# A change to a kernel

A Trainium2 kernel in Tile. Each change is traced through the code before it is run; then its result is given, and at the end why.

## The inputs

From the reference program:

~~~python
D_MODEL = 1024
BATCH = 1
SEQ = 256
DEPTH = 2
N_A_LAYERS = DEPTH // 2
N_B_LAYERS = DEPTH - N_A_LAYERS
N_META = 16
EPS = 1e-6
NEG_INF = -1e30
D_FF = 2816
GLA_HEADS = 4
GLA_DK = D_MODEL // 2 // GLA_HEADS
GLA_DV = D_MODEL // GLA_HEADS
GLA_QK = GLA_HEADS * GLA_DK
GLA_V = GLA_HEADS * GLA_DV
GLA_RANK = 16
GLA_TAU = 16.0
GLA_IN = 2 * GLA_QK + 2 * GLA_V + GLA_RANK
CHUNK = 64
N_Q_HEADS = 16
N_KV_HEADS = 4
HEAD_DIM = 64
GROUP = N_Q_HEADS // N_KV_HEADS
WINDOW = 128
ROT_DIM = HEAD_DIM // 4
ROPE_THETA = 500000.0
DEPTH_2 = 1
HG_HEADS = 4
HG_DK = 128
HG_DV = 128
HG_KEY_WIDTH = HG_HEADS * HG_DK
HG_WIDTH = HG_HEADS * HG_DV
HG_CHUNK = 64
MB_HEADS = 8
MB_DH = 64
MB_WIDTH = MB_HEADS * MB_DH
MB_BLOCK = 256
MB_TOPK = 3
MB_QCHUNK = 16
REL_BUCKETS = 32
REL_MAX_DIST = 128
N_GROUPS = 4
EXPERTS_PER_GROUP = 8
N_EXPERTS = N_GROUPS * EXPERTS_PER_GROUP
TOP_K = 2
EXPERT_HIDDEN = 512
MOE_BLOCK = 128
DN_ALPHA = (2.0 * DEPTH_2) ** 0.25
DN_BETA = (8.0 * DEPTH_2) ** -0.25
def setup_inputs(seed=0):
    out = dict(first_inputs(seed))
    for name, value in second_inputs(seed + 1).items():
        if name != "x":
            out[name + "_2"] = value
    return out
def setup_inputs(seed=0):
    import zlib
    import numpy as np
    out = dict(_drawn_inputs(seed))
    spreads = {}
    factors = {'gla_norm': 2.706,
     'kv_norm': 3.182,
     'swa_sinks': 8.0,
     'b_in_2': 8.0,
     'lb_logits_2': 7.995,
     'hg_norm_g_2': 3.565,
     'rel_bias_2': 3.22,
     'b_group_2': 38.335,
     'b_expert_2': 24.197,
     'ln2_b_2': 2.809}
    for name, (base, spread) in spreads.items():
        noise = np.random.default_rng([zlib.crc32(name.encode()), seed]).standard_normal(out[name].shape)
        drawn = base * np.exp(spread * noise) if base else spread * noise
        out[name] = __import__('jax').numpy.asarray(drawn.astype(out[name].dtype))
    for name, factor in factors.items():
        out[name] = (out[name] * factor).astype(out[name].dtype)
    return out
~~~

## The kernel

This version passes the check below. Parts that the changes do not touch are left out, as marked.

~~~python
import math
from contextlib import ExitStack, contextmanager
import numpy as np
import concourse.bass as bass
import concourse.tile as tile
from concourse import mybir
F32 = mybir.dt.float32
F32R = mybir.dt.float32r
AF = mybir.ActivationFunctionType
ALU = mybir.AluOpType
AX = mybir.AxisListType.X
PSUM = bass.MemoryType.PSUM
P = 128
D = 1024
KT = D // P
NM = 16
S = 256
L = NM + S
DFF = 2816
NF = DFF // P
EPS = 1e-6
CH = 2048
HALF = 1024
NEG = -1e30
NE = 32
CAP = 64
ALPHA = 2.0 ** 0.25
CUTS = ((0, NM), (NM, P), (NM + P, P))
NATIVE_GU = (5,)
NATIVE_DN = ()
RAW2 = 6
XQ = 12
GATHER = {
    (0, 5): (0,), (0, 6): (1,), (1, 5): (2,), (2, 5): (3,),
    (3, 4): (4,), (3, 5): (5,), (3, 6): (6,), (3, 7): (7,),
}
class Weights:
    def __init__(self, raw, n):
        self.raw, self.n, self.parts = raw, n, {}
    def __call__(self, c, n):
        hi, lo = self.parts[c // HALF]
        c %= HALF
        return hi[:, c : c + n], lo[:, c : c + n]
class Net:
    def __init__(self, nc, tc, A, ctx):
        self.nc, self.tc, self.A, self.ctx = nc, tc, A, ctx
        self.V, self.TT = nc.vector, nc.vector.tensor_tensor
        self.stt, self.act = nc.vector.scalar_tensor_tensor, nc.scalar.activation
        self.mmul = nc.tensor.matmul
        self.c = {}
        pool = lambda name, bufs: ctx.enter_context(tc.tile_pool(name=name, bufs=bufs))
        self.const = pool("const", 1)
        self.raw = pool("raw", 5)
        self.whl = pool("whl", 4)
        self.yp = pool("yp", 1)
        self.rings, self.pairs, self.turn, self.half = [self.raw], [self.whl], 0, 0
    @contextmanager
    def dense_pools(self):
        with ExitStack() as st:
            pool = lambda **k: st.enter_context(self.tc.tile_pool(**k))
            self.xp = pool(name="xp", bufs=1)
            self.h = self.xp.tile([P, KT, L], F32, name="h")
            self.tmp = pool(name="tmp", bufs=2)
            self.pmm = pool(name="pmm", bufs=5, space=PSUM)
            self.pax = pool(name="pax", bufs=3, space=PSUM)
            self.xh = self.xp.tile([P, KT, L], F32R, name="xh")
            self.xl = self.xp.tile([P, KT, L], F32R, name="xl")
            yield
    def consts(self, pool, names):
        for k in names:
            ap = self.A[k]
            shape = list(ap.shape)
            if k.startswith("mask_b"):
                n = shape[1] * shape[2]
                raw = self.raw.tile([P, CH], F32, tag="raw", name="raw_mask")[:, :n]
                self.nc.gpsimd.dma_start(raw, ap)
                t = pool.tile(shape, mybir.dt.uint8, name="c_" + k)
                self.V.tensor_copy(t, raw.rearrange("p (l t) -> p l t", t=P))
            else:
                t = pool.tile(shape, F32, name="c_" + k)
                self.nc.gpsimd.dma_start(t, ap)
            self.c[k] = t
    def mm(self, name="mm"):
        return self.pmm.tile([P, 512], F32, tag="mm", name=name)
    def ax(self, name="ax"):
        return self.pax.tile([P, 512], F32, tag="ax", name=name)
    def t(self, n, bufs=7):
        return self.tmp.tile([P, L], F32, tag="t", name="t", bufs=bufs)[:, :n]
    def work(self, n, tag):
        return self.tmp.tile([P, L], F32, tag=tag, name=tag)[:, :n]
    def ln_exp(self, after):
        with self.tc.issue_after(after.ins):
            self.nc.scalar.preload_act_table_set("natural_log_exp_and_others")
    def split(self, hi, lo, src):
        self.nc.scalar.copy(hi, src)
        self.TT(lo, src, hi.bitcast(F32), op=ALU.subtract)
    def load(self, ap, n=CH, start=True):
        ring = self.rings[self.turn % len(self.rings)]
        self.turn += 1
        raw = ring.tile([P, CH], F32, tag="raw", name="raw")
        if start:
            self.nc.sync.dma_start(raw[:, :n], ap)
        return Weights(raw, n)
    def split_weights(self, w, native=()):
        for i, c in enumerate(range(0, w.n, HALF)):
            if i in native:
                continue
            e = min(HALF, w.n - c)
            ring = self.pairs[self.half % len(self.pairs)]
            self.half += 1
            hi = ring.tile([P, HALF], F32R, tag="whi", name="whi")
            lo = ring.tile([P, HALF], F32R, tag="wlo", name="wlo")
            self.split(hi[:, :e], lo[:, :e], w.raw[:, c : c + e])
            w.parts[i] = (hi, lo)
        return w
    def weights(self, ap, n, native=()):
        return self.split_weights(self.load(ap, n), native)
    def mm3(self, ps, w, x, start, stop):
        self.mmul(ps, w[0], x[0], start=start, stop=False)
        self.mmul(ps, w[0], x[1], start=False, stop=False)
        self.mmul(ps, w[1], x[0], start=False, stop=stop)
    def rstd(self, parts, T, n, eps_tile, tag="rstd"):
        ps = self.ax("ps_sum")[:, :T]
# ... lines 124 to 126 left out
        self.act(s, ps, AF.Ln, bias=eps_tile, scale=1.0 / n)
# ... lines 128 to 136 left out
    def square(self, src, T):
        sq = self.t(T)
        self.act(sq, src, AF.Square)
        return sq
    def add_sq(self, acc, src, T, first):
        if first:
            self.act(acc, src, AF.Square)
        else:
            sq = self.square(src, T)
            self.TT(acc, acc, sq, op=ALU.add)
    def linear(self, get, nk, ntile, x, T, evac, lead=False, first=None):
        ps = {}
        def step(w, i, m, k):
            if k == 0:
                ps[m] = self.mm()[:, :T]
            xk = (x[0][:, k, :T], x[1][:, k, :T])
            self.mm3(ps[m], w((k * 2 + i) * P, P), xk, k == 0, k == nk - 1)
            if k == nk - 1:
                if first and m == 0:
                    first()
                evac(m, ps[m])
        c = 0
        if lead:
            ws = [get(0), get(1)]
            for k in range(nk):
                for m in range(4):
                    step(ws[m // 2], m % 2, m, k)
            c = 2
        for c in range(c, ntile // 2):
# ... lines 166 to 184 left out
    def split_x(self, j, k, T):
        src = self.h[:, k, L - T :]
        hi, lo = self.xh[:, k, :T], self.xl[:, k, :T]
        if j is None:
            self.split(hi, lo, src)
            return
        g = self.gains[:, j, k : k + 1]
        self.act(hi, src, AF.Copy, scale=g)
        self.stt(lo, src, g, hi.bitcast(F32), op0=ALU.mult, op1=ALU.subtract)
    def sum_sq(self, T):
        acc = self.work(T, "acc")
        for k in range(KT):
            self.add_sq(acc, self.h[:, k, L - T :], T, k == 0)
        return acc
    def rstd_h(self, T, tag="rstd"):
        return self.rstd([self.sum_sq(T)], T, D, self.eps6, tag)
    def enter(self, j, T):
        for k in range(KT):
            self.split_x(j, k, T)
    def out_proj(self, W, nk, x, T, j, half, nxt, nT, lead=False):
        y = self.y
        acc = self.work(T, "acc")
        last = []
        def evac(m, ps):
            if m < KT - 1:
                self.add_sq(acc, ps, T, m == 0)
            else:
                last.append(self.square(ps, T))
            ins = self.nc.scalar.copy(y[:, m, :T], ps)
            if m == KT - 3:
                self.ln_exp(ins)
# ... lines 216 to 218 left out
        else:
            nh = W.shape[0] // KT
            kk = nk // nh
            for m in range(KT):
# ... lines 223 to 229 left out
                evac(m, ps)
        r = self.rstd([acc] + last, T, D, self.eps6, tag="rstd2")
        gains = self.half_gains if half else self.gains
        for k in range(KT):
# ... lines 234 to 238 left out
    def ffn(self, T, layer, which, nxt, nT, r=None, between=None):
# ... lines 240 to 243 left out
        R = [r]
        def first():
            R[0] = self.rstd_h(T) if r is None else r
        with self.tc.tile_pool(name="ffn", bufs=1) as fp:
            fhi = fp.tile([P, NF, T], F32R, name="fhi")
            flo = fp.tile([P, NF, T], F32R, name="flo")
# ... lines 250 to 263 left out
            def get(c):
                if idx == 0 and c < 2:
                    return self.split_weights(self.early[c])
                return self.weights(A["w_ffn_in"][idx, c], CH)
# ... lines 268 to 273 left out
    def by_token(self, v, vM, vA, c0):
        pv = self.ax("pv")
        for n, (t0, tn) in enumerate(CUTS):
            self.nc.tensor.transpose(
                pv[:tn, n * P : n * P + P], v[:, t0 : t0 + tn], self.c["ident"]
            )
        self.nc.scalar.copy(vM[:, c0 : c0 + P], pv[:NM, :P])
        self.V.tensor_copy(
            vA[:, :, c0 : c0 + P], pv[:, P : 3 * P].rearrange("p (n c) -> p n c", n=2)
        )
    def gla(self):
# ... lines 285 to 287 left out
        R = []
        with self.tc.tile_pool(name="gla", bufs=1) as gp:
            sr = gp.tile([P, 8, T], F32, name="sr")
            for hd in range(4):
                qk = gp.tile([P, 2, T], F32, tag="qk", name="qk", bufs=2)
                vM = gp.tile([NM, 256], F32, tag="vM", name="vM", bufs=2)
                vA = gp.tile([P, 2, 256], F32, tag="vA", name="vA", bufs=2)
                def evac(m, ps):
                    if m < 2:
                        self.TT(qk[:, m], ps, R[0], op=ALU.mult)
                    else:
                        v = self.t(T)
                        self.TT(v, ps, R[0], op=ALU.mult)
                        self.by_token(v, vM, vA, (m - 2) * P)
# ... lines 302 to 307 left out
            def evac_r(m, ps):
                t = self.t(T)
                self.TT(t, ps, R[0], op=ALU.mult)
                self.act(sr[:, m], t, AF.Silu)
# ... lines 312 to 318 left out
    def gla_decay(self, gp, x, r):
        T = L
        wlr = self.raw.tile([P, CH], F32, tag="raw", name="wlr")[:, : KT * NM]
        self.nc.sync.dma_start(wlr, self.A["gla_w_lr"])
        lh = gp.tile([P, KT * NM], F32R, name="lh")
        ll = gp.tile([P, KT * NM], F32R, name="ll")
        self.split(lh, ll, wlr)
        ps = self.mm()[:NM, :T]
# ... lines 327 to 330 left out
        lr = gp.tile([NM + 1, T], F32, name="lr")
# ... lines 332 to 334 left out
        for n, (t0, tn) in enumerate(CUTS):
            z = self.ax("z")[:tn]
            self.mmul(z, lr[:, t0 : t0 + tn], self.c["gla_gate"], start=True, stop=True)
            a = gp.tile([P, 512], F32, tag="gabs", name="gabs", bufs=2)[:tn]
# ... lines 339 to 341 left out
            g = gp.tile([P, 512], F32, name=f"gk{n}")[:tn]
# ... lines 343 to 345 left out
    def gla_head(self, gp, hd, q, k, vM, vA, gk, ot):
        T, TT, stt, mmul, V = L, self.TT, self.stt, self.mmul, self.V
        hs = slice(hd * P, hd * P + P)
        w = lambda n, name: gp.tile([P, n], F32, tag=name, name=name, bufs=2)
# ... lines 350 to 359 left out
        def ex(o, i, c, s):
            bias = (ref if s < 0 else neg)[:, c : c + 1]
            self.act(o, i, AF.Exp, bias=bias, scale=s)
# ... lines 363 to 380 left out
        pm = self.ax("pm")[:NM, :T]
# ... lines 382 to 387 left out
        at, am = w(3 * P, "gat"), w(T, "gam")[:NM]
# ... lines 389 to 411 left out
    def rope(self, dsts, src, T, cos, sin):
        ps = self.ax("ps_rope")[:, :T]
        self.mmul(ps, self.c["rot"], src, start=True, stop=True)
        a = self.t(T)
        self.TT(a, ps, sin, op=ALU.mult)
        b = self.t(T)
        self.TT(b, src, cos, op=ALU.mult)
        for rows, dst in dsts:
            self.TT(dst, a[rows], b[rows], op=ALU.add)
    def shared_kv(self):
        T = L
        self.kz = self.blk.tile([P, 2, 2, L], F32, name="kz")
        self.vA = self.blk.tile([P, 2, 2 * P], F32, name="kvA")
        self.vM = self.blk.tile([NM, 2 * P], F32, name="kvM")
        self.nc.gpsimd.memset(self.kz, 0.0)
        R = []
        def evac(m, ps):
            t = self.t(T)
            self.TT(t, ps, R[0], op=ALU.mult)
            if m < 2:
                halves = [(slice(0, 64), 0), (slice(64, P), 1)]
                dst = [(rows, self.kz[rows, m, z]) for rows, z in halves]
                self.rope(dst, t, T, self.c["cos"], self.c["sin"])
            else:
                self.by_token(t, self.vM, self.vA, (m - 2) * P)
        get = lambda c: self.weights(self.A["w_kv"][c], CH)
        first = lambda: R.append(self.rstd_h(T))
        self.linear(get, KT, 4, (self.xh, self.xl), T, evac, lead=True, first=first)
        return R[0]
    def swa(self):
        nc, A, T = self.nc, self.A, S
        x = (self.xh, self.xl)
        R = []
        with self.tc.tile_pool(name="swa", bufs=1) as sp:
            q = sp.tile([P, 8, T], F32, name="sq")
            oh = sp.tile([P, 8, T], F32R, name="oh")
            ol = sp.tile([P, 8, T], F32R, name="ol")
# ... lines 449 to 451 left out
            def attend(u):
                self.swa_values(sp, po, oh, ol, *u)
            for p2 in range(2):
                def evac(m, ps):
                    t = self.t(T)
                    self.TT(t, ps, R[0], op=ALU.mult)
                    dst = [(slice(0, P), q[:, p2 * 4 + m])]
                    self.rope(dst, t, T, self.c["cos_q"], self.c["sin_q"])
# ... lines 460 to 468 left out
    def swa_scores(self, sp, q, p2, n, jj):
        nk = NM + (n + 1) * P
        mask = self.c["mask_swa%d" % n]
        s = sp.tile([P, 2, 2, L], F32, tag="ss", name="ss", bufs=3)
        st = sp.tile([P, 4, 4], F32, tag="sst", name="sst", bufs=3)
# ... lines 474 to 521 left out
    def swa_values(self, sp, po, oh, ol, p2, n, jj, s):
# ... lines 523 to 525 left out
        for i, (k0, kn) in enumerate(cuts):
# ... lines 527 to 533 left out
            st = sp.tile([P, 512], F32, tag="st", name="st", bufs=3)
# ... lines 535 to 549 left out
    def first_block(self):
        with self.tc.tile_pool(name="blk1", bufs=1) as self.blk:
# ... lines 552 to 563 left out
    def second_block_consts(self):
        self.consts(self.blk, [
            "b_in", "lb", "hg_norm",
        ])
        self.consts(self.attc, ["b_tok", "flip", "mask_b2"])
        self.consts(self.const, ["w_router", "b_router", "descend", "before", "iota"])
        lv = self.raw.tile([P, CH], F32, tag="raw", name="lv")[:, : 9 * P]
        self.nc.gpsimd.dma_start(lv, self.A["levels"])
        self.c["levels"] = self.attc.tile([P, 9 * P], F32R, name="levels")
        self.nc.scalar.copy(self.c["levels"], lv)
        self.wr = self.rel_bias_tiles()
    def rel_bias_tiles(self):
        nc = self.nc
        rb = self.attc.tile([33, 8], F32, name="rb")
        nc.vector.memset(rb, NEG)
        nc.gpsimd.dma_start(rb[:32], self.A["rel_bias"])
        hot = self.raw.tile([P, CH], F32, tag="raw", name="hot")[:33, :384]
        nc.gpsimd.dma_start(hot, self.A["buckets"])
        ps = self.ax("ps_rb")[:8, :384]
        nc.tensor.matmul(ps, rb, hot, start=True, stop=True)
        val = self.raw.tile([P, CH], F32, tag="raw", name="val")[:8, :384]
        nc.vector.tensor_copy(val, ps)
        scr = self.dram.tile([8, 384], F32, name="rb_scr")
        nc.gpsimd.dma_start(scr, val)
        wr = self.attc.tile([P, CH], F32, name="wr")
# ... lines 589 to 591 left out
    def rel_bias_flip(self, wr):
        nc = self.nc
        self.wt = self.attc.tile([P, 8, 256], F32, name="wt")
        wt = self.wt.rearrange("p h c -> p (h c)")
        for i in range(4):
            sl = slice(i * 512, i * 512 + 512)
            pf = self.ax("pf")
            nc.tensor.matmul(pf, self.c["flip"], wr[:, sl], start=True, stop=True)
            nc.vector.tensor_copy(wt[:, sl], pf)
    def lower_bound(self):
        V, TT, C = self.V, self.TT, self.c
        new = lambda n, name: self.blk.tile([P] + n, F32, name=name)
# ... lines 604 to 614 left out
    def mixers(self, right):
        nc, A, T = self.nc, self.A, S
        V, TT, stt, act, mmul = self.V, self.TT, self.stt, self.act, self.mmul
        C = self.c
        x = (self.xh, self.xl)
        bias = C["b_in"]
        nbias = self.blk.tile([P, 4], F32, name="nbias")
        V.tensor_scalar(nbias, bias[:, 4:8], -1.0, None, op0=ALU.mult)
        lb, oml = self.lower_bound()
        with self.tc.tile_pool(name="mix", bufs=1) as mp:
            def t_(n, name, dt=F32, tag=None):
                return mp.tile([P] + n, dt, tag=tag or name, name=name)
# ... lines 627 to 632 left out
            def silu(dst, src, b):
                s = self.t(T)
                act(s, src, AF.Sigmoid, bias=b)
                stt(dst, src, b, s, op0=ALU.add, op1=ALU.mult)
# ... lines 637 to 662 left out
            def lin(m0, m1, lead=False):
                get = lambda c: self.weights(A["w_in_2"][m0 // 2 + c], CH)
                ev = lambda m, ps: evac(m0 + m, ps)
                self.linear(get, KT, m1 - m0, x, T, ev, lead)
            def tok(dst, j):
                bb = C["b_tok"][:, j * 512 : j * 512 + 512]
                ev = lambda n, ps: TT(dst[:, n], ps, bb, op=ALU.add)
                self.linear_tok(A["w_tok_2"][j], x, ev)
            lin(4, 8, lead=True)
            lin(0, 4)
            ap = right.enter_context(self.tc.tile_pool(name="att", bufs=1, side="right"))
            at = ap.tile([P, 4, 3, P], F32, name="hat")
# ... lines 675 to 690 left out
            raw2 = self.tc.tile_pool(name="raw2", bufs=RAW2, side="right")
# ... lines 692 to 721 left out
            def product(w, n, kk):
                ts = slice(n * P, n * P + P)
                for j in range(2):
                    wh, wl = w(kk % 2 * D + j * 512, 512)
                    mmul(z[n][j], ch[:, kk, ts], wh, start=kk == 0, stop=False)
                    mmul(z[n][j], cl[:, kk, ts], wh, start=False, stop=False)
                    mmul(z[n][j], ch[:, kk, ts], wl, start=False, stop=kk == KT - 1)
# ... lines 729 to 742 left out
    def hgrn_scores(self, mp, at, hp, q, k, lfh, lfl):
        T = S
        V, TT, mmul, C = self.V, self.TT, self.mmul, self.c
        LV = C["levels"]
        hs = slice(2 * hp, 2 * hp + 2)
        for lv in range(9):
            if lv % 2 == 0 and lv < 8:
                exps = mp.tile([P, 2, 2, T], F32, tag="hex", name="hex", bufs=3)
# ... lines 751 to 796 left out
    def hgrn_out(self, at, vi, sg, o, oh, ol):
        T = S
# ... lines 799 to 814 left out
    def moba(self, mp, q, k, v, oh, ol):
        T = S
        V, mmul = self.V, self.mmul
        cols = (slice(0, P), slice(P, 3 * P))
        def scores(hd):
            hp, rows = hd // 2, slice(hd % 2 * 64, hd % 2 * 64 + 64)
            ps = self.ax("pms")
            both = mp.tile([P, 2, 512], F32, tag="hex", name="ms", bufs=3)
            s = both[:, 0, : 3 * P]
            st = mp.tile([P, 4], F32, tag="mst", name="mst", bufs=3)
# ... lines 825 to 843 left out
            for n, cs in enumerate(cols):
                V.tensor_scalar(s[:, cs], s[:, cs], st[:, 2 + n : 3 + n], None, op0=ALU.mult)
            return s, both[:, 1, : 3 * P]
        po = {}
        def values(hd, s, pT):
            hp, rows = hd // 2, slice(hd % 2 * 64, hd % 2 * 64 + 64)
            if hd % 2 == 0:
                po[0] = self.mm("pmo")[:, :T]
            pt = self.ax("pmt")[:, : 3 * P]
            for i in range(3):
                sl = slice(i * P, i * P + P)
                self.nc.tensor.transpose(pt[:, sl], s[:, sl], self.c["ident"])
            self.nc.scalar.copy(pT, pt)
            vs = slice(hd * 64, hd * 64 + 64)
            mmul(po[0][rows], v[:, 0, vs], pT[:, : 2 * P], start=True, stop=False)
            mmul(po[0][rows, P:], v[:, 1, vs], pT[:, 2 * P :], start=False, stop=True)
            if hd % 2:
                self.split(oh[:, hp], ol[:, hp], po[0])
        s = scores(0)
        for hd in range(8):
            nxt = scores(hd + 1) if hd < 7 else None
            values(hd, *s)
            s = nxt
    def layer_stats(self, pool, src):
        bs = pool.tile([P, 2, 6], F32, tag="bs", name="bs", bufs=2)
        for j in range(2):
            self.V.bn_stats(bs[:, j], src[j])
        mv = pool.tile([P, 2], F32, tag="mv", name="mv", bufs=2)
        self.V.bn_aggr(mv, bs)
        sd = pool.tile([P, 1], F32, tag="sd", name="sd", bufs=2)
        self.act(sd, mv[:, 1:2], AF.Sqrt, bias=self.eps5)
        self.V.reciprocal(sd, sd)
        return mv[:, 0:1], sd
    def normalise(self, dst, src, mean, r, g, b):
        self.stt(dst, src, mean, g, op0=ALU.subtract, op1=ALU.mult)
        self.stt(dst, dst, r, b, op0=ALU.mult, op1=ALU.add)
    def layer_norm_route(self, z, ln1):
        xt = self.yp.tile([P, 2, D], F32, tag="y", name="xt")
        xf = self.h
        with self.tc.tile_pool(name="rt", bufs=1, side="right") as rt:
# ... lines 884 to 904 left out
    def route(self, rt, pl):
# ... lines 906 to 908 left out
        C = self.c
        t_ = lambda n, name: rt.tile([P, 2] + n, F32, name=name)
# ... lines 911 to 915 left out
        def first_max(src, n, name):
            m = t_([1], name + "m")
            V.reduce_max(m, src, axis=AX)
            oh = t_([n], name + "o")
            TT(oh, src, bc(m, n), op=ALU.is_ge)
            i = t_([1], name + "i")
            order = C["descend"][:, :n].rearrange("p (o n) -> p o n", o=1)
            TT(oh, oh, order.broadcast_to([P, 2, n]), op=ALU.mult)
            V.reduce_max(i, oh, axis=AX)
            TT(oh, oh, bc(i, n), op=ALU.is_ge)
            return m, oh
# ... lines 927 to 939 left out
        small = lambda name, shape, dt=F32: self.const.tile([P] + shape, dt, name=name)
        rank, wgt = small("rank", [2, 32]), small("wgt", [2, 32])
        mmul = nc.tensor.matmul
# ... lines 943 to 955 left out
        )
        ts_(rank, rank, -1.0, None, op0=ALU.add)
        cm = rt.tile([P, 1], F32, name="cm")
        V.reduce_max(cm, pr[:, 64:96], axis=AX)
# ... lines 960 to 978 left out
    def pm(self, name):
        return self.pm_pool.tile([P, 512], F32, tag="pm", name=name)
    def moe(self, xt, rank, wgt, ci, out):
        nc, tc = self.nc, self.tc
        with ExitStack() as st:
            pool = lambda **k: st.enter_context(tc.tile_pool(reuse_waits="tile", **k))
            mo = pool(name="moe", bufs=1)
            self.rings, self.turn = [self.raw2] * RAW2 + [self.raw] * 5, 0
            self.pairs, self.half = [self.whl] * 4, 0
            pacc = pool(name="pacc", bufs=1, space=PSUM)
            self.pgu = pool(name="pgu", bufs=2, space=PSUM)
            self.pm_pool = pool(name="pm", bufs=2, space=PSUM)
            xth = mo.tile([P, 2, D], F32R, name="xth")
            xtl = mo.tile([P, 2, D], F32R, name="xtl")
            ln2 = mo.tile([P, 2, D], F32, name="ln2")
            nc.gpsimd.dma_start(ln2, self.A["ln2"])
            acc = [
                [pacc.tile([P, 512], F32, name=f"acc{n}{j}") for j in range(2)]
                for n in range(2)
            ]
            ml = dict(name="ml", bufs=1, reuse_waits="tile")
            ET = mybir.EngineType
            engines = {ET.PE, ET.Activation, ET.DVE}
            with tc.tile_pool(**ml) as ml, tc.manual_schedule(engines=engines):
                self.experts(ml, xt, xth, xtl, rank, wgt, acc)
            rv = nc.values_load(ci[0:1, 0:1])
            with tc.If(rv > CAP):
                self.overflow(xth, xtl, rank, wgt, acc)
            self.layer_norm_out(ln2, acc, out)
    def experts(self, ml, xt, xth, xtl, rank, wgt, acc):
        nc, A, C = self.nc, self.A, self.c
        V, TT, stt, mmul, act = self.V, self.TT, self.stt, self.mmul, self.act
        tile_ = lambda shape, tag, bufs=1, dt=F32: ml.tile(
# ... lines 1012 to 1015 left out
        sch, scl = (ml.tile([P, P], F32R, name=name) for name in ("sch", "scl"))
        self.split(sch, scl, self.scaled)
        fold = ml.tile([P, CAP], F32, name="fold")
        TT(fold, C["ident"][:, :CAP], C["ident"][:, CAP:], op=ALU.add)
        pieces = []
        for e in range(NE + 1):
            if e < NE:
                pieces += [("gu", e, k) for k in range(KT)]
            if e:
# ... lines 1025 to 1027 left out
        def loads():
            ring = len(self.rings)
            while len(chunks) < nchunk and (
                len(chunks) < ring or left[len(chunks) - ring] == 0
            ):
                kind, e, k = pieces[2 * len(chunks)]
                src = A["w_gu"] if kind == "gu" else A["w_dn"]
                chunks.append(self.load(src[e, k // 2]))
        def native(i):
            kind, _, k = pieces[i]
            return k in (NATIVE_GU if kind == "gu" else NATIVE_DN)
        def splits():
            while done["split"] < len(pieces) and done["live"] < len(self.pairs):
                i = done["split"]
                done["split"] += 1
                if native(i):
                    continue
                ring = self.pairs[self.half % len(self.pairs)]
                self.half += 1
                hi = ring.tile([P, HALF], F32R, tag="whi", name="whi")
                lo = ring.tile([P, HALF], F32R, tag="wlo", name="wlo")
                w = chunks[i // 2]
                self.split(hi, lo, w.raw[:, i % 2 * D : i % 2 * D + D])
                w.parts[i % 2] = (hi, lo)
                done["live"] += 1
                left[i // 2] -= 1
                loads()
        def product(i, pss, xs, first, last):
            w = chunks[i // 2]
            for j in range(2):
                sl = slice(j * 512, j * 512 + 512)
                if native(i):
                    wj = w.raw[:, i % 2 * D + j * 512 : i % 2 * D + j * 512 + 512]
                    mmul(pss[j], xs.bitcast(F32), wj, start=first, stop=last)
                else:
                    hi, lo = w.parts[i % 2]
                    mmul(pss[j], xs, hi[:, sl], start=first, stop=False)
                    mmul(pss[j], xs, lo[:, sl], start=False, stop=last)
            if native(i):
                left[i // 2] -= 1
            else:
                done["live"] -= 1
            loads()
            splits()
        G, xq = {}, {}
        def one_hot(q):
            es = slice(4 * q, 4 * q + 4)
            G[q] = tile_([P, 2, 4, 2, CAP], "G", 2, F32R)
            io = C["iota"].rearrange("p (o c) -> p o c", o=1).broadcast_to([P, 4, CAP])
            for z in range(2):
                for n in range(2):
                    col = rank[:, n, es].rearrange("p (e o) -> p e o", o=1)
                    col = col.broadcast_to([P, 4, CAP])
                    TT(G[q][:, n, :, z], io, col, op=ALU.is_equal)
        def gather(q, k):
            ps = self.pm("pg")
            for z, src in enumerate((xth, xtl)):
                for n in range(2):
                    pz = ps[:, z * 256 : z * 256 + 256]
                    xk = src[:, n, k * P : k * P + P]
                    mmul(pz, xk, G[q][:, n, :, 0], start=n == 0, stop=n == 1)
            return ps
        def gathered(q, k, ps, copy):
            xq[q, k] = tile_([P, 4, 2, CAP], "xq", XQ, F32R)
            copy(xq[q, k], ps.rearrange("p (z e c) -> p e z c", z=2, e=4))
        def gate_up(i, e, k, pss):
            xs = xq[e // 4, k][:, e % 4].rearrange("p z c -> p (z c)")
            product(i, pss, xs, k == 0, k == KT - 1)
        def copy_sums(pss):
            gs = tile_([P, 2, 512], "gs")
            for j in range(2):
                nc.scalar.copy(gs[:, j], pss[j])
            return gs
        def turn(gs):
            ps = self.pm("pht")
            for j in range(2):
                for k in range(4):
                    po = ps[:, (4 * j + k) * CAP : (4 * j + k + 1) * CAP]
                    mmul(po, gs[:, j, k * P : k * P + P], fold, start=True, stop=True)
            return ps
        def hidden(ps):
            sl = tile_([P, 4 * CAP], "sl")
            act(sl, ps[:, : 4 * CAP], AF.Silu)
            hid = tile_([P, 4 * CAP], "hid")
            TT(hid, sl, ps[:, 4 * CAP :], op=ALU.mult)
            return hid
        def hidden_split(hid):
            hT = tile_([P, 4, 2, CAP], "hT", 1, F32R)
            hv = hid.rearrange("p (k c) -> p k c", k=4)
            self.split(hT[:, :, 0], hT[:, :, 1], hv)
            return hT
        def slots(e):
            ps = self.pm("psT")
            ge = [
                G[e // 4][:, n, e % 4].rearrange("p z c -> p (z c)").bitcast(F32)
                for n in range(2)
            ]
            for n in range(2):
                nc.tensor.transpose(ps[:, n * P : n * P + P], ge[n], C["ident"])
            pw = ps[:, 2 * P : 2 * P + 1]
            for n in range(2):
                mmul(pw, ge[n], wgt[:, n, e : e + 1], start=n == 0, stop=n == 1)
            return ps
        def slots_copy(ps):
            sT = tile_([P, 2 * P], "sT", 1, F32R)
            nc.scalar.copy(sT, ps[:, : 2 * P])
            ws = tile_([P, 1], "ws")
            V.tensor_copy(ws, ps[:, 2 * P : 2 * P + 1])
            return sT, ws
        def down(i, k, py, hT):
            product(i, py, hT[:, k].rearrange("p z c -> p (z c)"), k == 0, k == 3)
        def weighted(py, ws):
            y = self.yp.tile([P, 2, 2, 512], F32R, tag="y", name="ye")
            for j in range(2):
                act(y[:, 0, j], py[j], AF.Copy, scale=ws)
                yh = y[:, 0, j].bitcast(F32)
                stt(y[:, 1, j], py[j], ws, yh, op0=ALU.mult, op1=ALU.subtract)
            return y
        def scatter(e, sT, y):
            for n in range(2):
                for j in range(2):
                    for z in range(2):
                        mmul(
                            acc[n][j],
                            sT[:, n * P : n * P + P],
                            y[:, z, j],
                            start=False,
                            stop=e == NE - 1 and z == 1,
                        )
        loads()
        splits()
        one_hot(0)
        for n in range(2):
            for j in range(2):
                cs = slice(j * 512, j * 512 + 512)
                for i, (s, x) in enumerate(((sch, xth), (sch, xtl), (scl, xth))):
                    mmul(acc[n][j], s, x[:, n, cs], start=i == 0, stop=False)
        pend = {}
        for k in range(2):
            pend[k] = gather(0, k)
        gs = sT = ws = y = None
        i = 0
        for e in range(-1, NE):
            nxt = e + 1
            q, x = divmod(nxt, 4)
            if nxt < NE:
                pss = [self.pgu.tile([P, 512], F32, tag="gu", name="gu") for _ in range(2)]
            for k in range(KT):
                if e < 0:
                    gathered(0, k, pend.pop(k), V.tensor_copy if k % 2 else nc.scalar.copy)
                if nxt < NE:
                    gate_up(i, nxt, k, pss)
                    i += 1
                if e < 0 and k + 2 < KT:
                    pend[k + 2] = gather(0, k + 2)
                for gq, gk, ps in pend.pop("gather", ()):
                    gathered(gq, gk, ps, nc.scalar.copy)
                if k == 3 and x == 0 and q + 1 < NE // 4:
                    one_hot(q + 1)
                if e >= 0:
                    if k == 1:
                        ph = turn(gs)
                    elif k == 2:
                        hid = hidden(ph)
                        if e:
                            scatter(e - 1, sT, y)
                    elif k == 3:
                        hT = hidden_split(hid)
                        pT = slots(e)
                    elif k == 4:
                        sT, ws = slots_copy(pT)
                if q + 1 < NE // 4:
                    for gk in GATHER.get((x, k), ()):
                        pend.setdefault("gather", []).append((q + 1, gk, gather(q + 1, gk)))
            for gq, gk, ps in pend.pop("gather", ()):
                gathered(gq, gk, ps, nc.scalar.copy)
            if nxt < NE:
                gs = copy_sums(pss)
            if e >= 0:
                py = [self.pm("py") for _ in range(2)]
                for k in range(4):
                    down(i, k, py, hT)
                    i += 1
                y = weighted(py, ws)
        scatter(NE - 1, sT, y)
    def layer_norm_out(self, ln2, acc, out):
        with self.tc.tile_pool(name="ln", bufs=1) as ln:
            for n in range(2):
                mean, r = self.layer_stats(ln, acc[n])
                v = ln.tile([P, D], F32, tag="v", name="v", bufs=2)
                for j in range(2):
                    cs = slice(j * 512, j * 512 + 512)
                    self.normalise(v[:, cs], acc[n][j], mean, r, ln2[:, 0, cs], ln2[:, 1, cs])
                    self.nc.sync.dma_start(out[n * P : n * P + P, cs], v[:, cs])
    def overflow(self, xth, xtl, rank, wgt, acc):
        nc, A, C = self.nc, self.A, self.c
        V, TT = nc.vector, nc.vector.tensor_tensor
        mmul = nc.tensor.matmul
        with ExitStack() as st:
            pool = lambda **k: st.enter_context(self.tc.tile_pool(**k))
            ov = pool(name="ov", bufs=1)
            dr = pool(name="ovd", bufs=1, space=bass.MemoryType.DRAM)
            over = ov.tile([P, 2, NE], F32, name="over")
            V.tensor_scalar(over, rank, CAP - 0.5, None, op0=ALU.is_ge)
            TT(over, over, wgt, op=ALU.mult)
            wT = ov.tile([NE, S], F32, name="wT")
            ps = self.pm("pw")
            for n in range(2):
                nc.tensor.transpose(ps[:NE, n * P : n * P + P], over[:, n], C["ident"])
            V.tensor_copy(wT, ps[:NE, :S])
            scr = dr.tile([NE, S], F32, name="w_scr")
            nc.sync.dma_start(scr, wT)
            x1 = ov.tile([P, KT, S], F32, name="x1")
            for k in range(KT):
                ps = self.pm("ox")[:, :S]
                for n in range(2):
                    for z, src in enumerate((xth, xtl)):
# ... lines 1245 to 1248 left out
            ya = ov.tile([P, KT, S], F32, name="ya")
            V.memset(ya, 0.0)
            with self.tc.For_i(0, NE, 1) as e:
                wb = ov.tile([P, S], F32, name="wb")
                row = scr[bass.ds(e, 1), :]
                nc.sync.dma_start(wb, row.broadcast_to([P, S]))
                hid = ov.tile([P, 4, S], F32, name="ohid")
                hacc = ov.tile([P, 8, S], F32, name="hacc")
                V.memset(hacc, 0.0)
                for c in range(4):
                    w = self.raw.tile([P, CH], F32, tag="raw", name="ow")
                    nc.sync.dma_start(w, A["w_gu"][bass.ds(e, 1), c].rearrange("o p n -> (o p) n"))
                    for m in range(8):
                        ps = self.pm("og")[:, :S]
                        for kk in range(2):
                            mmul(
# ... lines 1265 to 1275 left out
                for c in range(2):
                    w = self.raw.tile([P, CH], F32, tag="raw", name="ow")
                    nc.sync.dma_start(w, A["w_dn"][bass.ds(e, 1), c].rearrange("o p n -> (o p) n"))
                    for m in range(8):
                        ps = self.pm("od")[:, :S]
                        for kk in range(2):
                            mmul(
# ... lines 1283 to 1289 left out
            for n in range(2):
                for j in range(2):
                    ps = self.pm("ot")
                    for k in range(4):
                        src = ya[:, j * 4 + k, n * P : n * P + P]
                        nc.tensor.transpose(ps[:, k * P : k * P + P], src, C["ident"])
                    t = ov.tile([P, 512], F32, name="ot")
                    V.tensor_copy(t, ps)
                    TT(acc[n][j], acc[n][j], t, op=ALU.add)
    def setup(self):
        nc = self.nc
        new = lambda shape, name: self.const.tile(shape, F32, name=name)
        self.consts(self.const, ["gains", "ident"])
        w_in = self.A["w_ffn_in"]
        self.early = [self.load(w_in[0, c], start=False) for c in range(2)]
        def start(k, n, half=None):
            nc.sync.dma_start(self.h[:, k : k + n], self.A["h0"][:, k : k + n])
            for c in range(0 if half is None else 2):
                sl = slice(half * HALF, half * HALF + HALF)
                nc.sync.dma_start(self.early[c].raw[:, sl], w_in[0, c, :, sl])
# ... lines 1310 to 1312 left out
        self.gains = self.c["gains"]
        self.half_gains = new([P, 13, KT], "half_gains")
        nc.scalar.mul(self.half_gains, self.gains, 0.5)
        self.ones = new([P, P], "ones")
        nc.vector.memset(self.ones, 1.0)
        self.eps6 = new([P, 1], "eps6")
        nc.vector.memset(self.eps6, EPS)
        self.eps5 = new([P, 1], "eps5")
        nc.vector.memset(self.eps5, 1e-5)
        self.mhalf_eps = {id(self.eps6): -0.5 * EPS, id(self.eps5): -0.5e-5}
        self.y = self.yp.tile([P, KT, L], F32, tag="y", name="y")
        self.scaled = new([P, P], "scaled")
        nc.vector.tensor_scalar(self.scaled, self.c["ident"], ALPHA, None, op0=ALU.mult)
def kmajor(w, cols):
    K, M = w.shape
    return np.ascontiguousarray(
        w.reshape(K // P, P, M // cols, cols).transpose(2, 1, 0, 3)
    ).reshape(M // cols, P, K // P * cols)
def layouts(i):
# ... lines 1332 to 1334 left out
    o["h0"] = np.ascontiguousarray(h0.T.reshape(KT, P, L).transpose(1, 0, 2))
    gains = np.concatenate([a["norm_gains"].reshape(12, D), a["kv_norm"][None]])
    o["gains"] = np.ascontiguousarray(gains.reshape(13, KT, P).transpose(2, 0, 1))
    w = a["w_ffn_in"].reshape(4, D, 2, NF, P).transpose(0, 1, 3, 2, 4)
# ... lines 1339 to 1390 left out
    for name, src, n in (("w_gu", "w_gate_up_2", 4), ("w_dn", "w_down_2", 2)):
        w = a[src][0].reshape(NE, n, 2, P, D).transpose(0, 1, 3, 2, 4)
        o[name] = np.ascontiguousarray(w).reshape(NE, n, P, CH)
    ln = np.concatenate([a["ln2_g_2"], a["ln2_b_2"]])
    o["ln2"] = np.ascontiguousarray(np.broadcast_to(ln, (P, 2, D)))
    f = np.float32
    inv = np.power(f(500000.0), -np.arange(0, 16, 2, dtype=f) / f(16))
    ang = np.arange(L, dtype=f)[None] * inv[:, None]
    cos, sin = np.ones((2, 64, L), f), np.zeros((2, 64, L), f)
    cos[:, :8] = cos[:, 8:16] = np.cos(ang)
# ... lines 1401 to 1409 left out
    o["rot"] = rot
    i0, j0 = np.arange(P)[:, None], np.arange(P)[None]
    neg = lambda ok: np.where(ok, f(0), f(-1e30))
    m0 = np.zeros((P, NM), f)
# ... lines 1414 to 1418 left out
    o["tri_m"] = np.concatenate([le[:16, :16], np.ones((16, S))], axis=1).astype(np.float32) / 16
    o["mask_b1"] = le[:, None].copy()
    o["flip"] = np.ascontiguousarray(np.eye(P, dtype=f)[::-1])
    dist = 255 - np.arange(384)
    d = np.maximum(dist, 1).astype(f)
    big = 16 + (np.log(d / f(16)) / f(math.log(8.0)) * f(16)).astype(np.int32)
    bucket = np.where(dist < 0, 32, np.where(dist < 16, dist, np.minimum(big, 31)))
    o["buckets"] = (np.arange(33)[:, None] == bucket[None]).astype(f)
    si, ti = np.arange(P)[:, None], np.arange(P)[None]
    levels = [si > ti, si <= ti]
    masks = []
# ... lines 1430 to 1443 left out
def build(nc, A, out):
    with tile.TileContext(nc) as tc, ExitStack() as ctx:
        net = Net(nc, tc, A, ctx)
        with net.dense_pools():
            net.setup()
            net.first_block()
            dram = tc.tile_pool(name="dram", bufs=1, space=bass.MemoryType.DRAM)
            right = ExitStack()
            with tc.tile_pool(name="blk2", bufs=1) as net.blk, dram as net.dram:
                attc = tc.tile_pool(name="attc", bufs=1, side="right")
                net.attc = right.enter_context(attc)
                net.ffn(S, 1, 1, None, S, between=net.second_block_consts)
                routed = net.mixers(right)
        net.moe(*routed, out)
def kernel(**inputs):
# ... lines 1459 to 1462 left out
    for name, a in layouts(inputs).items():
        arrays["in_" + name] = a
        A[name] = nc.dram_tensor(
            "in_" + name, a.shape, mybir.dt.from_np(a.dtype), kind="ExternalInput"
        ).ap()
    out = nc.dram_tensor("out_0_dram", (S, D), F32, kind="ExternalOutput").ap()
# ... lines 1469 to 1472 left out
~~~

## The check

Each version is built for the chip and then run in the instruction-level simulator with its race detector on. The run must end, and the outputs must be finite and agree with the reference within bounds. A version can fail by a data race, a semaphore race, a deadlock, NaN or inf, wrong values, a read of memory that it has not written, or a refusal by the build. The simulator fills memory that was never written with NaN and refuses most reads of bytes that still belong to an earlier tile. Tile gives a tile its slot at its first write; tiles of one tag take their slots in the order in which the code first writes them, while other ready work may be reordered; a deadlock over slots is found when the kernel is built.

## Change 1, to the kernel above

~~~diff
--- before.py
+++ after.py
@@ -26,9 +26,11 @@
 CAP = 64
 ALPHA = 2.0 ** 0.25
 CUTS = ((0, NM), (NM, P), (NM + P, P))
-NATIVE_GU = (5,)
+NATIVE_GU = (1,)
 NATIVE_DN = ()
 RAW2 = 6
+WHL2 = 1
+SCATTER = {2: (0, 0), 4: (0, 1), 8: (1, 0), 9: (1, 1)}
 XQ = 12
 GATHER = {
     (0, 5): (0,), (0, 6): (1,), (1, 5): (2,), (2, 5): (3,),
@@ -1068,7 +1070,6 @@
             else:
                 done["live"] -= 1
             loads()
-            splits()
         G, xq = {}, {}
         def one_hot(q):
             es = slice(4 * q, 4 * q + 4)
@@ -1098,13 +1099,10 @@
             for j in range(2):
                 nc.scalar.copy(gs[:, j], pss[j])
             return gs
-        def turn(gs):
-            ps = self.pm("pht")
-            for j in range(2):
-                for k in range(4):
-                    po = ps[:, (4 * j + k) * CAP : (4 * j + k + 1) * CAP]
-                    mmul(po, gs[:, j, k * P : k * P + P], fold, start=True, stop=True)
-            return ps
+        def turn(ps, gs, j):
+            for k in range(4):
+                po = ps[:, (4 * j + k) * CAP : (4 * j + k + 1) * CAP]
+                mmul(po, gs[:, j, k * P : k * P + P], fold, start=True, stop=True)
         def hidden(ps):
             sl = tile_([P, 4 * CAP], "sl")
             act(sl, ps[:, : 4 * CAP], AF.Silu)
@@ -1129,7 +1127,7 @@
                 mmul(pw, ge[n], wgt[:, n, e : e + 1], start=n == 0, stop=n == 1)
             return ps
         def slots_copy(ps):
-            sT = tile_([P, 2 * P], "sT", 1, F32R)
+            sT = tile_([P, 2 * P], "sT", 2, F32R)
             nc.scalar.copy(sT, ps[:, : 2 * P])
             ws = tile_([P, 1], "ws")
             V.tensor_copy(ws, ps[:, 2 * P : 2 * P + 1])
@@ -1143,17 +1141,11 @@
                 yh = y[:, 0, j].bitcast(F32)
                 stt(y[:, 1, j], py[j], ws, yh, op0=ALU.mult, op1=ALU.subtract)
             return y
-        def scatter(e, sT, y):
-            for n in range(2):
-                for j in range(2):
-                    for z in range(2):
-                        mmul(
-                            acc[n][j],
-                            sT[:, n * P : n * P + P],
-                            y[:, z, j],
-                            start=False,
-                            stop=e == NE - 1 and z == 1,
-                        )
+        def scatter(e, sT, y, n, j):
+            st = sT[:, n * P : n * P + P]
+            last = e == NE - 1
+            mmul(acc[n][j], st, y[:, 0, j], start=False, stop=False)
+            mmul(acc[n][j], st, y[:, 1, j], start=False, stop=last)
         loads()
         splits()
         one_hot(0)
@@ -1165,7 +1157,7 @@
         pend = {}
         for k in range(2):
             pend[k] = gather(0, k)
-        gs = sT = ws = y = None
+        gs = prev = new = None
         i = 0
         for e in range(-1, NE):
             nxt = e + 1
@@ -1185,31 +1177,44 @@
                 if k == 3 and x == 0 and q + 1 < NE // 4:
                     one_hot(q + 1)
                 if e >= 0:
-                    if k == 1:
-                        ph = turn(gs)
+                    if k == 0:
+                        ph = self.pm("pht")
+                        turn(ph, gs, 0)
+                    elif k == 1:
+                        turn(ph, gs, 1)
                     elif k == 2:
                         hid = hidden(ph)
-                        if e:
-                            scatter(e - 1, sT, y)
                     elif k == 3:
                         hT = hidden_split(hid)
                         pT = slots(e)
                     elif k == 4:
-                        sT, ws = slots_copy(pT)
+                        new = slots_copy(pT)
+                if e > 0 and k in SCATTER:
+                    scatter(e - 1, *prev, *SCATTER[k])
                 if q + 1 < NE // 4:
                     for gk in GATHER.get((x, k), ()):
                         pend.setdefault("gather", []).append((q + 1, gk, gather(q + 1, gk)))
+                if k < KT - 1:
+                    splits()
             for gq, gk, ps in pend.pop("gather", ()):
                 gathered(gq, gk, ps, nc.scalar.copy)
             if nxt < NE:
                 gs = copy_sums(pss)
+            splits()
             if e >= 0:
                 py = [self.pm("py") for _ in range(2)]
                 for k in range(4):
                     down(i, k, py, hT)
                     i += 1
-                y = weighted(py, ws)
-        scatter(NE - 1, sT, y)
+                    if e > 0 and KT + k in SCATTER:
+                        scatter(e - 1, *prev, *SCATTER[KT + k])
+                    if k < 3:
+                        splits()
+                prev = (new[0], weighted(py, new[1]))
+                splits()
+        for n in range(2):
+            for j in range(2):
+                scatter(NE - 1, *prev, n, j)
     def layer_norm_out(self, ln2, acc, out):
         with self.tc.tile_pool(name="ln", bufs=1) as ln:
             for n in range(2):
~~~

### Trace

1. The diff, in order.
 - Constants: `NATIVE_GU` goes from `(5,)` to `(1,)`. `SCATTER` maps 2, 4, 8, 9 to the four (n, j) pairs. `WHL2 = 1` is added and no printed line uses it.
 - `product`: its trailing `splits()` is removed (tags `whi`/`wlo`, 4 slots each).
 - `turn`: takes `ps, gs, j`, one half per call, on a `pm` bank.
 - `slots_copy`: `sT` goes from 1 slot to 2, 1 KiB more per partition.
 - `scatter`: one (n, j) per call, two matmuls into `acc[n][j]`.
 - Main loop: `pht` opens at k = 0, scatters are spread over k = 2, 4 and the first two `down` steps, `splits()` is called explicitly, `prev`/`new` replace `sT, ws, y`, and four scatters close the loop.

2. Native piece. The initial `splits()` fills `live` to 4: piece 0, skip 1, then 2, 3, 4. Piece 1 runs through `if native(i): wj = w.raw[...]` with `start=first`. For gate-up `first` is k == 0, so piece 1 neither opens nor closes the group, as piece 5 did not. The raw half is written by the load of chunk 0, which is started before use. Is chunk 0's ring slot reloaded too early? `loads()` wants `left[len(chunks) - ring] == 0`, and the native branch does `left[i // 2] -= 1` after its matmuls are written. The initial value of `left` is in left-out lines. The lines that use it count two halves per chunk whichever k is native, so the reload follows both readers. The operands remain FP32 on both sides through `xs.bitcast(F32)`.

3. Is every piece split before its product, now that `product` does not refill?
 - First trip, e = -1: product 0 drops `live` to 3, and `if k < KT - 1: splits()` splits piece 5. Product 1 is native, `live` stays 4, and the refill does nothing. Product 2 gives piece 6, and so on. After k = 7 the skipped refill is made good by the `splits()` after `copy_sums(pss)`.
 - Middle trip: after gate-up k = 7 that same call runs before `down(i, 0)`. `down` steps 0, 1, 2 refill under `if k < 3`, and step 3 refills after `weighted`. There is one call between any two products.
 - Last trip, e = 31: `nxt = 32`, no gate-up; `splits()` finds no further piece or a full `live`. The four `down` pieces were the last in `pieces` and were split ahead.
 No product meets a missing `w.parts` entry, and `live` never exceeds 4, the slot count.

4. Can a split on ACT or DVE wait for PE work that itself waits for that split? A refilled slot belongs to a product written earlier on PE. At the end of a `down` trip ACT runs `weighted` before its refill. `weighted` needs `down` 3, whose piece was split several products before, so PE reaches it. After gate-up k = 7, `copy_sums` precedes the refill and needs product 7, split long before. Each edge points back in code order.

5. `pm` has 2 slots. For e >= 0 the order is `pht` (k = 0), `psT` (k = 3), gathers, `py`, `py`. `pht` takes a slot of the previous `py` pair, which `weighted` of the previous trip reads, on ACT and DVE before this trip. `hidden(ph)` reads it at k = 2. `psT` takes the other slot and is read at k = 4 by `slots_copy`. With x = 3, the gather at k = 4 takes `pht`'s slot, that at k = 5 takes `psT`'s; each one is copied at the next k before the next gather. The last is copied after the k loop, before `py`. Holding `pht` from k = 0 does not collide, since `GATHER` has no key below k = 4.

6. The forward slot wait in trip e = -1. At k = 5, `gather(0, 7)` takes the slot of (0, 5), and `gather(1, 0)` needs that of (0, 6), copied at k = 6 on ACT. ACT now has the k = 5 refill between. Does that refill depend on PE after `gather(1, 0)`? Its pair slot was freed by product 5, which stands before the gather on PE, and its raw chunk arrives by DMA into a ring slot never yet reused. ACT passes on and copies (0, 6). At k = 6, `gather(1, 1)` takes the slot of (1, 0), copied at k = 6 on ACT before it; the DVE half of the k = 6 refill needs product 6, again before the gather. No cycle.

7. The other forward wait: `one_hot(q + 1)` at x = 0, k = 3. For q = 1, e = 3, `G[2]` needs the slot of `G[0]`, which `slots(3)` reads later in the same k. DVE waits for PE. Before `slots(3)` PE has gate-up 0 to 3, both `turn` halves, and `scatter(2, ..., 0, 0)` at k = 2. Gate-up 3 uses a pair split by the end of k = 2, on DVE ahead of `one_hot`. The scatter uses `y` from the previous `weighted`. `psT`'s slot was freed by that `weighted`. The k = 3 refill now lies behind `one_hot` on DVE, but no PE instruction up to `slots(3)` uses it. PE reaches `slots(3)`, and DVE is released.

8. `y`, one slot of tag `y`. y(e-1) is read at k = 2, 4 and KT+0, KT+1 of trip e; `weighted(py, new[1])` follows `down` 3. All four reads stand before the next first write. Trip 0: `e > 0` is false, nothing reads `prev`. Trip 1 uses `prev` from trip 0. After the loop the four pairs run for e = 31. `SCATTER` holds each pair once.

9. `sT` and `ws`. At trip e, k = 4, `new = slots_copy(pT)` writes sT(e) while sT(e-1) is still to be read at k = 4 (the scatter follows), 8 and 9. Two slots hold both. sT(e) reuses the slot of sT(e-2), last read at step KT+1 of trip e-1. `ws` keeps one slot: ws(e-1) was last read by the earlier `weighted`. With one `sT` slot this would have stuck; `tile_([P, 2 * P], "sT", 2, F32R)` closes it.

10. Bits in PSUM. The Trainium skill's PSUM page says a `first_mm` clears bits of the whole bank in the written quadrants, not data. `turn` uses `start=True` eight times in one bank, with gate-up matmuls now between halves. Each is a complete single-matmul sum, so cleared bits cost nothing, and gate-up lies in `pgu` banks. The `acc` banks are four separate tiles opened once by the scaled identity; every scatter has `start=False`, so no later one clears them. `stop=last` falls on the second matmul of e = 31 in each bank, as before.

11. Transposition data: `turn(ph, gs, 0)` at k = 0 reads `gs[:, 0]`, written by `copy_sums` of the previous trip. That copy also frees the two `pgu` banks for gate-up k = 0. `gs` is rewritten only after both halves. `hidden` at k = 2 reads all 512 columns, 256 from each half. `new` and `prev` are assigned before use, and `turn`'s inner `k` is local.

12. Space. KiB per partition: raw 40, raw2 48, whl 32, yp 8.5, moe 24, and in `ml` 1 + 0.25 + 8 + 24 + 4 + 1 + 1 + 2 + 2 = 43.25. That is 195.75 KiB, plus constants of about 5 whose full list is partly left out. The Trainium skill gives about 208 usable on trn2. The 1 KiB growth fits by this estimate, with the constants' exact total unproven. PSUM is 4 + 2 + 2 = 8 banks, unchanged.

13. Weighing. No fault was found. The riskiest new access is the late read of sT(e-1) and y(e-1) at `down` steps 0 and 1, after sT(e) is written; the second `sT` slot and the place of `weighted` after those steps close it. The remaining doubt is the left-out constants in the space sum and the builder's slot waits in steps 6 and 7. The forecast is a pass.

Verdict before the run: it passes the check (chance of passing: 88 in 100).

### Result

The version passed the check.

## Why change 1 passed

A near version deadlocked:

~~~text
DeadlockException: Deadlock detected!
Tile sT_15436 (needed by I-15437, InstTensorCopy from kernel.py::1131) is waiting for a slot of tag 'sT' (without tag= or offset=, a tile's tag is its name) of pool 'ml' (bufs=1); all of that tag's slots are held by sT_15288.
Tile raw_15459 (needed by I-15460, InstDMACopy from kernel.py::104) is waiting for a slot of tag 'raw' (without tag= or offset=, a tile's tag is its name) of pool 'raw2' (bufs=6); all of that tag's slots are held by raw_15158, raw_15244, raw_15246, raw_15392, raw_15394, raw_15430.
[cut]
~~~

From that version to this one:

~~~diff
--- before.py
+++ after.py
@@ -1128,5 +1128,5 @@
             return ps
         def slots_copy(ps):
-            sT = tile_([P, 2 * P], "sT", 1, F32R)
+            sT = tile_([P, 2 * P], "sT", 2, F32R)
             nc.scalar.copy(sT, ps[:, : 2 * P])
             ws = tile_([P, 1], "ws")
~~~

The place most likely to break is the life of `sT`. The copy `nc.scalar.copy(sT, ps[:, : 2 * P])` runs at k = 4 of trip e. Expert e-1 still has scatters to come: `SCATTER` puts (0, 1) at k = 4, after the copy, and (1, 0) and (1, 1) after `down` steps 0 and 1. The new and old `sT` must therefore live together, and `tile_([P, 2 * P], "sT", 2, F32R)` gives both a slot.

The near version differs only in that 2, which was 1. Its message says that the copy's `sT_15436` waits for a slot of tag `sT`, held by `sT_15288`, with `bufs=1`. The holder is freed only after the scatters at the `down` steps. Those stand behind `py = [self.pm("py") for _ in range(2)]`, which needs both `pm` slots, one of them the bank that the waiting copy must read. That chain is read from the code; the message does not print it. The wait for `raw_15459` is likely a consequence.

The rule, from Tile's behaviour as given with the check and from the message, is that a tile takes a slot at its first write and waits until one is free. `y` needs only one slot, since `weighted` comes after all four scatters.

On a chip. No chip run of this version is shown, and a pass in the simulator leaves that open.

The trace in hindsight. The forecast was right. Step 9 decided it: it names the two live `sT` tiles and says "With one `sT` slot this would have stuck", which the near run shows.

Step 5 is false for one trip. It says for e >= 0 that "`pht` takes a slot of the previous `py` pair". At e = 0 there is no earlier `py`; the two latest `pm` tiles are gathers (1, 0) and (1, 1), copied at k = 6 and k = 7 of trip -1. The slot is free either way.

Step 2 rested on the left-out start of `left`, and step 12 on a guess of about 5 KiB for constants; its 195.75 KiB recounts correctly. The pass settles that the build found room, and the slot waits of steps 6 and 7, for the builder and simulator.

To carry over. When a consumer is spread past the point where its operand's next copy is written, count how many tiles of that tag are alive at that first write and compare with its slots. Check also whether the remaining readers stand behind work that needs the waiting copy.
